# A change to a kernel

A Trainium2 kernel in Tile for eight cores. Each change is traced through the code before it is run; then its result is given, and at the end why.

## The reference

~~~python
import math
import jax, jax.numpy as jnp
from jax import lax
import numpy as np
D_MODEL = 1024
BATCH = 1
SEQ = 1024
DEPTH = 2
N_MIXERS = 2
N_POOL_LAYERS = (DEPTH + 1) // 2
N_MLSTM_LAYERS = DEPTH // 2
POOL_WINDOWS = (2, 4, 8, 16)
N_POOL_GROUPS = len(POOL_WINDOWS)
POOL_GROUP_DIM = D_MODEL // N_POOL_GROUPS
N_HEADS = 4
DV = D_MODEL // N_HEADS
DQK = DV // 2
CHUNK = 64
QK_W = N_HEADS * DQK
V_W = N_HEADS * DV
MLSTM_IN_W = 2 * QK_W + 2 * V_W + 2 * N_HEADS
D_FF = int(math.ceil(8 * D_MODEL / 3 / 256) * 256)
EPS = 1e-6
kernel_name = "hybrid_pool_mlstm_swiglu_trunk"
def rms_norm(x, g):
    xf = x.astype(jnp.float32)
    y = xf * lax.rsqrt(jnp.mean(xf * xf, axis=-1, keepdims=True) + EPS)
    return y.astype(x.dtype) * g
def pool_mixer(x, w, scale):
    B, S, D = x.shape
    xg = x.reshape(B, S, N_POOL_GROUPS, POOL_GROUP_DIM).astype(jnp.float32)
    cs = jnp.cumsum(xg, axis=1)
    pos = jnp.arange(1, S + 1, dtype=jnp.float32)
    outs = []
    for g, win in enumerate(POOL_WINDOWS):
        c = cs[:, :, g]
        prev = jnp.pad(c[:, :S - win], ((0, 0), (win, 0), (0, 0)))
        cnt = jnp.minimum(pos, float(win))[None, :, None]
        outs.append((c - prev) / cnt)
    pooled = jnp.stack(outs, axis=2) - xg
    y = jnp.einsum('bsgc,gcd->bsgd', pooled.astype(x.dtype), w).reshape(B, S, D)
    return y * scale
def mlstm_chunkwise(q, k, v, i_pre, logf):
    B, H, S, _ = q.shape
    nc = S // CHUNK
    def to_chunks(a):
        a = a.reshape(a.shape[:2] + (nc, CHUNK) + a.shape[3:])
        return jnp.moveaxis(a, 2, 0)
    xs = (to_chunks(q), to_chunks(k), to_chunks(v), to_chunks(i_pre), to_chunks(logf))
    causal = jnp.tril(jnp.ones((CHUNK, CHUNK), dtype=bool))
    def step(carry, inp):
        C, n, m = carry
        qc, kc, vc, ic, fc = inp
        b = jnp.cumsum(fc, axis=-1)
        log_d = b[..., :, None] - b[..., None, :] + ic[..., None, :]
        log_d = jnp.where(causal, log_d, -jnp.inf)
        log_inter = b + m[..., None]
        m_t = jnp.maximum(log_inter, jnp.max(log_d, axis=-1))
        d = jnp.exp(log_d - m_t[..., None])
        inter = jnp.exp(log_inter - m_t)
        s = jnp.einsum('bhtk,bhsk->bhts', qc, kc) * d
        num = inter[..., None] * jnp.einsum('bhtk,bhkv->bhtv', qc, C) \
            + jnp.einsum('bhts,bhsv->bhtv', s, vc)
        den = inter * jnp.einsum('bhtk,bhk->bht', qc, n) + jnp.sum(s, axis=-1)
        h = num / jnp.maximum(jnp.abs(den), jnp.exp(-m_t))[..., None]
        m_new = m_t[..., -1]
        decay = jnp.exp(b[..., -1] + m - m_new)
        w = jnp.exp(b[..., -1:] - b + ic - m_new[..., None])
        kw = kc * w[..., None]
        C_new = decay[..., None, None] * C + jnp.einsum('bhsk,bhsv->bhkv', kw, vc)
        n_new = decay[..., None] * n + jnp.sum(kw, axis=2)
        return (C_new, n_new, m_new), h
    init = (jnp.zeros((B, H, DQK, DV), jnp.float32),
            jnp.zeros((B, H, DQK), jnp.float32),
            jnp.zeros((B, H), jnp.float32))
    _, hs = lax.scan(step, init, xs)
    return jnp.moveaxis(hs, 0, 2).reshape(B, H, S, DV)
def mlstm_mixer(x, w_in, gate_bias, head_norm, w_out):
    B, S, _ = x.shape
    proj = x @ w_in
    q, k, v, o, gates = jnp.split(proj, [QK_W, 2 * QK_W, 2 * QK_W + V_W, 2 * QK_W + 2 * V_W], axis=-1)
    gates = gates.astype(jnp.float32) + gate_bias.astype(jnp.float32)
    i_pre = jnp.transpose(gates[..., :N_HEADS], (0, 2, 1))
    logf = jax.nn.log_sigmoid(jnp.transpose(gates[..., N_HEADS:], (0, 2, 1)))
    def heads(a, d):
        return jnp.transpose(a.reshape(B, S, N_HEADS, d), (0, 2, 1, 3)).astype(jnp.float32)
    qh = heads(q, DQK) * (DQK ** -0.5)
    kh = heads(k, DQK)
    vh = heads(v, DV)
    h = mlstm_chunkwise(qh, kh, vh, i_pre, logf)
    h = jnp.transpose(h, (0, 2, 1, 3))
    h = h * lax.rsqrt(jnp.mean(h * h, axis=-1, keepdims=True) + EPS)
    h = h.reshape(B, S, V_W).astype(x.dtype) * head_norm
    h = h * jax.nn.sigmoid(o)
    return h @ w_out
def swiglu(x, w_in, w_out):
    gu = x @ w_in
    g, u = gu[..., :D_FF], gu[..., D_FF:]
    return (jax.nn.silu(g) * u) @ w_out
def setup_float32(seed: int = 0) -> dict:
    key = jax.random.key(0)
    ks = jax.random.split(key, 16)
    f32 = jnp.float32
    nrm = lambda k, shape, s: jax.random.normal(k, shape, f32) * s
    fgate_bias = jnp.linspace(3.0, 6.0, N_HEADS, dtype=f32)
    gate_bias = jnp.concatenate([
        nrm(ks[6], (N_MLSTM_LAYERS, N_HEADS), 0.1),
        fgate_bias[None, :] + nrm(ks[7], (N_MLSTM_LAYERS, N_HEADS), 0.1)], axis=-1)
    return {
        "x": nrm(ks[0], (BATCH, SEQ, D_MODEL), 1.0),
        "pool_norm": 1.0 + nrm(ks[1], (N_POOL_LAYERS, D_MODEL), 0.02),
        "pool_w": nrm(ks[2], (N_POOL_LAYERS, N_POOL_GROUPS, POOL_GROUP_DIM, POOL_GROUP_DIM), POOL_GROUP_DIM ** -0.5),
        "pool_scale": 0.5 + nrm(ks[3], (N_POOL_LAYERS, D_MODEL), 0.05),
        "mlstm_norm": 1.0 + nrm(ks[4], (N_MLSTM_LAYERS, D_MODEL), 0.02),
        "mlstm_w_in": nrm(ks[5], (N_MLSTM_LAYERS, D_MODEL, MLSTM_IN_W), D_MODEL ** -0.5),
        "mlstm_gate_bias": gate_bias,
        "mlstm_head_norm": 1.0 + nrm(ks[8], (N_MLSTM_LAYERS, V_W), 0.02),
        "mlstm_w_out": nrm(ks[9], (N_MLSTM_LAYERS, V_W, D_MODEL), V_W ** -0.5),
        "ffn_norm": 1.0 + nrm(ks[10], (DEPTH, D_MODEL), 0.02),
        "ffn_w_in": nrm(ks[11], (DEPTH, D_MODEL, 2 * D_FF), D_MODEL ** -0.5),
        "ffn_w_out": nrm(ks[12], (DEPTH, D_FF, D_MODEL), D_FF ** -0.5),
        "final_norm": 1.0 + nrm(ks[13], (D_MODEL,), 0.02),
    }
def reference_float32(x, pool_norm, pool_w, pool_scale, mlstm_norm, mlstm_w_in, mlstm_gate_bias,
              mlstm_head_norm, mlstm_w_out, ffn_norm, ffn_w_in, ffn_w_out, final_norm):
    h = x
    for i in range(DEPTH):
        j = i // N_MIXERS
        if i % N_MIXERS == 0:
            h = h + pool_mixer(rms_norm(h, pool_norm[j]), pool_w[j], pool_scale[j])
        else:
            h = h + mlstm_mixer(rms_norm(h, mlstm_norm[j]), mlstm_w_in[j], mlstm_gate_bias[j],
                                mlstm_head_norm[j], mlstm_w_out[j])
        h = h + swiglu(rms_norm(h, ffn_norm[i]), ffn_w_in[i], ffn_w_out[i])
    return rms_norm(h, final_norm)
_drawn_inputs = setup_float32
def setup_float32(seed=0):
    import zlib
    import numpy as np
    out = dict(_drawn_inputs(seed))
    spreads = {}
    factors = {'pool_norm': 4.416, 'mlstm_norm': 3.206, 'mlstm_head_norm': 6.903, 'final_norm': 2.741}
    for name, (base, spread) in spreads.items():
        noise = np.random.default_rng([zlib.crc32(name.encode()), seed]).standard_normal(out[name].shape)
        drawn = base * np.exp(spread * noise) if base else spread * noise
        out[name] = __import__('jax').numpy.asarray(drawn.astype(out[name].dtype))
    for name, factor in factors.items():
        out[name] = (out[name] * factor).astype(out[name].dtype)
    return out
def setup_inputs():
    return {k: jnp.asarray(v).astype(jnp.bfloat16) for k, v in setup_float32(0).items()}
def reference(**inputs):
    out = reference_float32(**{k: v.astype(jnp.float32) for k, v in inputs.items()})
    return jax.tree.map(lambda v: v.astype(jnp.bfloat16), out)
~~~

## The kernel

This version passes the check below. Parts that the changes do not touch are left out, as marked.

~~~python
import numpy as np
import ml_dtypes
import concourse.bass as bass
from concourse import mybir
from concourse.libnrt import (
    PhysicalAddress,
    get_dma_mask_from_physical,
    logical_to_physical_core_id,
)
F32 = mybir.dt.float32
BF16 = mybir.dt.bfloat16
ACTF = mybir.ActivationFunctionType
ALU = mybir.AluOpType
AX = mybir.AxisListType
POOL = mybir.EngineType.Pool
D = 1024
KB = 8
T = 256
DFF = 2816
FH = DFF // 2
NF = FH // 128
WINS = (2, 4, 8, 16)
EPS = 1e-6
BIG = 1e30
LNEXP = "natural_log_exp_and_others"
CHUNKS = ((0, 2), (2, 3), (5, 3), (8, 3))
# ... lines 27 to 33 stand in the diff
def _band_tables():
    band = np.zeros((4, 128, 4, 144), np.float32)
    band1 = np.zeros((128, 4, 128), np.float32)
    halo = np.zeros((4, 128, 4, 16), np.float32)
    for g, w in enumerate(WINS):
        for p in range(4):
            for t in range(T):
                cnt = min(p * T + t + 1, w)
                for s in range(max(t - w + 1, -16), t + 1):
                    v = 1.0 / cnt if p * T + s >= 0 else 0.0
                    if s == t:
# ... lines 45 to 63 left out
def _bounce(phys, dst):
    pa = PhysicalAddress.from_phys(dst)
    return pa, get_dma_mask_from_physical(phys, dst)
def kernel(tc, ins, outs):
    nc = tc.nc
    out = outs[0]
    pid = nc.partition_id()
    par = pid % 2
    pr = pid // 2
# ... lines 73 to 86 left out
    with ExitStack() as es:
        es.enter_context(tc.manual_schedule(engines={mybir.EngineType.PE, mybir.EngineType.Activation, mybir.EngineType.DVE}))
        const = es.enter_context(tc.tile_pool(name="const", bufs=1))
        wpool = es.enter_context(tc.tile_pool(name="wts", bufs=1))
        act_p = es.enter_context(tc.tile_pool(name="acts", bufs=1))
        work = es.enter_context(tc.tile_pool(name="work", bufs=3))
        ps = es.enter_context(tc.tile_pool(name="psum", bufs=1, space=bass.MemoryType.PSUM))
        def bank(dt=F32):
            return ps.tile([128, 512 if dt == F32 else 1024], dt, name="bank", tag="bank", bufs=8)
        SYNC = mybir.DependencyInfo(mybir.DependencyClass.Sync, mybir.DependencyReason.DATA)
        x = ins["x"]
        identb = const.tile([128, 128], BF16, name="identb")
# ... lines 99 to 104 left out
        pw = wpool.tile([128, 4, 2, 256], BF16, name="pw", tag="pw")
        vrow2 = const.tile([12, 128], BF16, name="vrow2")
        vsrc = ((vrow, 0, "pool_norm", 8), (vrow, 8, "ffn_norm", 16), (vrow2, 0, "mlstm_norm", 8), (vrow2, 8, "mlstm_head_norm", 4))
        def vload(eng, i):
            t_, r0, nm, n = vsrc[i]
            eng.dma_start(t_[r0 : r0 + n, :], ins[nm][:, :].rearrange("l (r c) -> (l r) c", c=128))
        pws = ins["pool_w"][0].rearrange("g (cb p) d -> p g cb d", p=128)
        pws_ = act_p.tile([128, 4, 2, 256], BF16, name="pws", tag="fin")
        sbc = act_p.tile([128, D], BF16, name="sbc", tag="fsb")
        ones1 = const.tile([128, 128], BF16, name="ones1")
        nc.vector.memset(ones1[:], 1.0)
        wrm = const.tile([128, 512], BF16, name="wrm")
        nc.vector.memset(wrm[:], 0.0)
        nc.vector.memset(xh[:], 0.0)
        nc.sync.dma_start(xb[:, 0, :], x[0, bass.ds(pr * T, 128), :])
        nc.scalar.dma_start(xh[0:16, :], x[0, bass.ds((pr * T + (D - 16)) % D, 16), :])
        nc.scalar.dma_start(identb[:], ident_d[:, :])
        vload(nc.scalar, 0)
        nc.scalar.preload_act_table_set(LNEXP)
        nc.sync.dma_start(xb[:, 1, :], x[0, bass.ds(pr * T + 128, 128), :])
        nc.gpsimd.dma_start(bandh[:], halo_d[bass.ds(pr, 1), :, :].rearrange("o s (g t) -> s (o g) t", g=4))
        nc.sync.dma_start(band[:], band_d[bass.ds(pr, 1), :, :].rearrange("o s (g t) -> s (o g) t", g=4))
        vload(nc.gpsimd, 1)
        nc.sync.dma_start(band1[:], band1_d[:, :].rearrange("s (g t) -> s g t", g=4))
        for i in range(2):
            nc.sync.dma_start(pw[:, i * 2 : i * 2 + 2], pws[:, i * 2 : i * 2 + 2])
            if i == 0:
                nc.sync.dma_start(sbc[:], ins["pool_scale"][0, :].partition_broadcast(128))
        loads = []
        depth_now = [4]
        def wload(dst, src):
            depth = depth_now[0]
            inst = nc.sync.dma_start(dst, src)
            if len(loads) >= depth:
                tc.add_manual_dep(inst.ins, loads[-depth].ins.name, SYNC, reason="few loads in flight")
            loads.append(inst)
        w_in = ins["ffn_w_in"]
        w_out = ins["ffn_w_out"]
        wi = [[None] * 4 for _ in range(2)]
        wo = [[None] * 4 for _ in range(2)]
        def load_ffn(l, small_loads=None):
            for c, (b0, nb) in enumerate(CHUNKS):
                n = nb * 128
                tg = wpool.tile([128, KB, n], BF16, name=f"wg{l}{c}", tag=f"wg{c}")
                tu = wpool.tile([128, KB, n], BF16, name=f"wu{l}{c}", tag=f"wu{c}")
                for kh in range(2):
                    for t_, off in ((tg, 0), (tu, DFF)):
                        src = w_in[l, :, bass.ds(par * FH + (off + b0 * 128), n)].rearrange("(kb p) n -> p kb n", p=128)
                        wload(t_[:, kh * 4 : kh * 4 + 4, :], src[:, kh * 4 : kh * 4 + 4, :])
                wi[l][c] = (tg, tu)
# ... lines 155 to 173 stand in the diff
            vload(nc.sync, 2)
            vload(nc.sync, 3)
            nc.sync.dma_start(tabs[:], tab_d[:, :].rearrange("p (a t) -> p a t", a=3))
            nc.sync.dma_start(gb[:, 0:2], ins["mlstm_gate_bias"][0, bass.ds(par * 2, 2)].partition_broadcast(128))
            nc.sync.dma_start(gb[:, 2:4], ins["mlstm_gate_bias"][0, bass.ds(par * 2 + 4, 2)].partition_broadcast(128))
# ... lines 179 to 186 stand in the diff
        nc.sync.dma_start(wgt[:, :, 0:2], cols(par * 2 + 3072, 2))
        nc.sync.dma_start(wgt[:, :, 2:4], cols(par * 2 + 3076, 2))
# ... lines 189 to 196 stand in the diff
        wmo_src = ins["mlstm_w_out"][0].rearrange("(b p) d -> p b d", p=128)
# ... lines 198 to 204 stand in the diff
        nc.vector.memset(epsb[:], EPS)
        lneps = const.tile([128, 1], F32, name="lneps")
        nc.vector.memset(lneps[:], float(np.log(EPS)))
        ones_d = const.tile([128, 128], BF16, name="ones_d")
        nc.vector.memset(ones_d[:], 1.0 / D)
        ones_h = const.tile([128, 128], BF16, name="ones_h")
        nc.vector.memset(ones_h[:], 1.0 / 256)
        onesf = const.tile([128, 128], F32, name="onesf")
        nc.vector.memset(onesf[:], 1.0)
        zer = const.tile([128, 128], F32, name="zer")
        nc.vector.memset(zer[:], 0.0)
        def keep_warm(n):
            wps = bank()
# ... lines 218 to 220 left out
        junk = [act_p.tile([128, 512], BF16, name=f"junk{i}", tag=("yo", "yo1")[i]) for i in range(2)]
        ssv = const.tile([128, 4], F32, name="ssv")
        nc.vector.memset(ssv[:], 1.0)
        rs = const.tile([128, 4], F32, name="rs")
        def ssq_split(src, np_, c):
            nc.scalar.activation(junk[0][0:np_, :], src[:, 0:512], ACTF.Square, accum_out=ssq[0:np_, c : c + 1])
            nc.vector.scalar_tensor_tensor(
                junk[1][0:np_, :], src[:, 512:D], 1.0, src[:, 512:D], op0=ALU.mult, op1=ALU.mult, accum_out=ssv[0:np_, c : c + 1]
            )
        def rstd_small(dst, src):
            nc.scalar.activation(dst, src, ACTF.Ln, scale=1.0 / D, bias=epsb[:])
            nc.scalar.activation(dst, dst, ACTF.Exp, scale=-0.5)
        def transposes(b):
            xp = bank(BF16)
            for j in range(KB):
                nc.tensor.transpose(xp[:, j * 128 : (j + 1) * 128], xb[:, b, j * 128 : (j + 1) * 128], identb[:])
            return xp
        yps = [bank() for _ in range(4)]
        for b in range(2):
            for j in range(KB):
                nc.tensor.matmul(
                    yps[j // 2][:, (j % 2) * T + b * 128 : (j % 2) * T + (b + 1) * 128],
                    lhsT=xb[:, b, j * 128 : (j + 1) * 128],
                    rhs=identb[:],
                    start=b == 0 and j % 2 == 0,
                    stop=False,
                    skip_group_check=True,
                )
        vps = bank(BF16)
        nc.tensor.transpose(vps[:, 0:24], vrow[:], identb[0:24, 0:24])
# ... lines 251 to 254 left out
        nc.vector.tensor_tensor(ssq[:, 0:3], ssq[:, 0:3], ssv[:, 0:3], op=ALU.add)
        rstd_small(rs[:, 0:3], ssq[:, 0:3])
        bs0 = act_p.tile([128, 4, 144], BF16, name="bs0", tag="qI")
        bs1 = const.tile([128, 4, 128], BF16, name="bs1")
        bsh = const.tile([128, 4, 16], BF16, name="bsh")
        nc.vector.tensor_scalar(bs0[:], band[:], rs[:, 0:1], None, op0=ALU.mult)
        nc.scalar.activation(bsh[:], bandh[:], ACTF.Copy, scale=rs[:, 1:2])
        nc.vector.tensor_scalar(bs1[:], band1[:], rs[:, 2:3], None, op0=ALU.mult)
        vec = const.tile([128, 24], F32, name="vec")
        vec2 = const.tile([128, 12], F32, name="vec2")
        g_pool, g_ml, g_f = vec[:, 0:8], vec2[:, 0:8], (vec[:, 8:16], vec[:, 16:24])
        hn = vec2[:, 8:12]
# ... lines 267 to 273 stand in the diff
            for cb in range(2):
                j = g * 2 + cb
                o = pp[:, cb * T : (cb + 1) * T]
                js = slice(j * 128, (j + 1) * 128)
                nc.tensor.matmul(o[:, 0:144], lhsT=xb[:, 0, js], rhs=bs0[:, g, :], start=True, stop=False, skip_group_check=True)
                nc.tensor.matmul(o[:, 128:256], lhsT=xb[:, 1, js], rhs=bs1[:, g, :], start=False, stop=False, skip_group_check=True)
                nc.tensor.matmul(o[:, 0:16], lhsT=xh[:, js], rhs=bsh[:, g, :], start=False, stop=True, skip_group_check=True)
            for cb in range(2):
                j = g * 2 + cb
                if g % 2:
                    nc.vector.tensor_scalar(pooled[:, j, :], pp[:, cb * T : (cb + 1) * T], g_pool[:, j : j + 1], None, op0=ALU.mult)
                else:
                    nc.scalar.activation(pooled[:, j, :], pp[:, cb * T : (cb + 1) * T], ACTF.Copy, scale=g_pool[:, j : j + 1])
        def square(src, n):
            sq = work.tile([128, 512], BF16, name="sq", tag="sq", bufs=4)
            sq = sq[:].rearrange("p (j t) -> p j t", j=n)
            nc.scalar.activation(sq, src, ACTF.Square)
            return sq
        def norm_mm(sqp, sqs, n0, n1):
            n = n1 - n0
            for jj in range(n):
                nc.tensor.matmul(sqp, lhsT=ones_d[:], rhs=sqs[:, jj, :], start=n0 + jj == 0, stop=n0 + jj == KB - 1)
        def rstd(sqp, n):
            rb = work.tile([128, n], F32, name="rb", tag=f"rb{n}", bufs=2)
            nc.scalar.activation(rb[:], sqp, ACTF.Ln, bias=epsb[:])
            nc.scalar.activation(rb[:], rb[:], ACTF.Exp, scale=-0.5)
            return rb
        def scale_h(xn, gv, rb, hs):
            for j in range(KB):
                nc.vector.scalar_tensor_tensor(
                    xn[:, j, hs], hT[:, j, hs], gv[:, j : j + 1], rb[:], op0=ALU.mult, op1=ALU.mult
                )
        sqs = []
        def pool_mix(g):
            yp = yps[g]
            for db in range(2):
                o = yp[:, db * T : (db + 1) * T]
                for cb in range(2):
                    nc.tensor.matmul(
                        o, lhsT=pws_[:, g, cb, db * 128 : (db + 1) * 128], rhs=pooled[:, g * 2 + cb, :], start=False, stop=cb == 1, skip_group_check=True
                    )
            hq = hT[:, g * 2 : g * 2 + 2, :]
            yv = yp[:].rearrange("p (j t) -> p j t", j=2)
            sq = work.tile([128, 512], BF16, name="sq", tag="sq", bufs=4)
            sqv = sq[:].rearrange("p (j t) -> p j t", j=2)
            if g % 2 == 0:
                nc.vector.tensor_copy(hq, yv)
                nc.vector.tensor_tensor(sqv, hq, hq, op=ALU.mult)
            else:
                nc.scalar.copy(hq, yv)
# ... lines 324 to 334 left out
        def ffn0_mm(gus, fs, hs, by_k):
# ... lines 336 to 339 left out
            for f, half, k in order:
                c, i = fblk[f]
                nc.tensor.matmul(
# ... lines 343 to 347 left out
                    skip_group_check=True,
                )
        def ffn0_act(gu, f):
            sg = work.tile([128, T], F32, name="sg", tag="sg", bufs=2)
            nc.scalar.activation(sg[:], gu[:, 0:T], ACTF.Silu)
            nc.vector.tensor_tensor(a0[:, f, :], gu[:, T : 2 * T], sg[:], op=ALU.mult)
        for g in range(4):
            eng = nc.vector if g < 2 else nc.gpsimd
# ... lines 356 to 371 left out
        rv0 = act_p.tile([128, 2, 2, 512], BF16, name="rv0", tag="rv0")
# ... lines 373 to 375 left out
        def pair_send(cc, pieces):
            for arm in tc.SwitchCoreId([POOL], n=128):
                dst = arm.pa.phys ^ 1
                assert dst == logical_to_physical_core_id(arm.logical ^ 1, 0, trn_type="TRN2")
                pa, mask = _bounce(arm.pa.phys, dst)
                inc = bin(mask).count("1")
                for rv_, sd, sem in pieces:
                    sd = sd(arm.logical % 2) if callable(sd) else sd
                    rv_ = rv_(arm.logical % 2) if callable(rv_) else rv_
                    cc.remote_dma(rv_, sd, remote_sem=sem, pid=pa.pnc, routing_id=pa.rid, dma_engine_mask=mask)
            return inc
        def quad_send(cc, src, dst, sem):
            for arm in tc.SwitchCoreId([POOL], n=128):
# ... lines 389 to 397 left out
                for k in range(3):
                    pa, _ = _bounce(arm.pa.phys, dsts[k])
                    transfers.append(
                        bass.RemoteDMATransfer(
                            dma_engine_mask=masks[k],
                            srcs=[src],
                            dsts=[bass.Dst(dst[:, k, :], rid=pa.rid, pnc=pa.pnc, write_sem=sem.sem)],
# ... lines 405 to 407 left out
                inc = sum(bin(m).count("1") for m in masks.values())
                cc.remote_dma_fused(transfers)
            cc.wait_inc(sem, inc, acquire=[dst])
        def out_half(mm, hf, hook1=None, hook2=None):
            hs = HS[hf]
# ... lines 413 to 423 left out
        def send_half(cc, rv, hf, sems):
            inc = pair_send(cc, [(rv[:, hf, dq, :], sb[:, hf, dq, :], sems[hf * 2 + dq]) for dq in range(2)])
            for dq in range(2):
                cc.wait_inc(sems[hf * 2 + dq], inc, acquire=[rv[:, hf, dq, :]])
        def recv_half(rv, hf):
            hs = HS[hf]
# ... lines 430 to 436 left out
        with tc.collective(replica_groups=GROUPS, shared_outs=shared, sems=10, alternate_barrier_sems=True) as cc:
# ... lines 438 to 455 left out
            st = {}
# ... lines 457 to 460 left out
            send_half(cc, rv0, 0, cc.sems[0:4])
# ... lines 462 to 467 left out
            send_half(cc, rv0, 1, cc.sems[0:4])
# ... lines 469 to 491 left out
            def v_mm(tb, vp, k0, k1):
                for k in range(k0, k1):
                    nc.tensor.matmul(vp[:], lhsT=xm[:, k, HS[tb]], rhs=wv[:, k, :], start=k == 0, stop=k == KB - 1)
                if k1 == KB:
                    nc.scalar.copy(vt[:, tb, :], vp[:])
# ... lines 497 to 502 left out
            def bcasts(tb):
                bb = bank()
# ... lines 505 to 511 left out
                for h in range(2):
                    init = Ml[:, h, 127:128] if tb else -BIG
                    nc.vector.tensor_tensor_scan(Ml[:, h, HS[tb]], bv[:, 1, h, :], zer[:], init, op0=ALU.max, op1=ALU.add)
                nc.scalar.copy(Bb[:, :, HS[tb]], bv[:, 0])
            def proj_T(w, nb, hs):
                o = bank()
                for b in range(nb):
                    for k in range(KB):
                        nc.tensor.matmul(
                            o[:, b * 128 : (b + 1) * 128], lhsT=w[:, k, b * 128 : (b + 1) * 128], rhs=xm[:, k, hs], start=k == 0, stop=k == KB - 1
                        )
                return o[:, 0 : nb * 128].rearrange("p (b t) -> p b t", b=nb)
            def proj_k(tb):
                o = proj_T(wk, 2, HS[tb])
                nc.vector.tensor_copy(kT[:, :, HS[tb]], o)
            def proj_q(tb):
                o = proj_T(wq, 2, HS[tb])
                nc.scalar.activation(qT[:, :, HS[tb]], o, ACTF.Copy, scale=float(128**-0.5))
            def gate_ln(tb):
                nc.scalar.activation(og[:, tb], og[:, tb], ACTF.Ln, bias=1.0)
                nc.scalar.activation(og[:, tb], og[:, tb], ACTF.Exp, scale=-1.0)
            def gate_hn(tb):
                for b in range(4):
                    nc.vector.tensor_scalar(og[:, tb, b, :], og[:, tb, b, :], hn[:, b : b + 1], None, op0=ALU.mult)
            vp = bank()
            gates(0, vp)
            nc.scalar.copy(vt[:, 0, :], vp[:])
            proj_k(0)
            r1 = recv_half(rv0, 1)
            cums(0)
# ... lines 542 to 549 stand in the diff
            nc.scalar.activation(og[:, 0], op0, ACTF.Exp, scale=-1.0)
            cums(1)
            vp = bank()
            v_mm(1, vp, 0, 2)
            bcasts(1)
            sc = act_p.tile([128, 4], F32, name="sc")
            nc.vector.tensor_copy(sc[:, 2:4], Ml[:, :, T - 1])
            nc.vector.tensor_copy(sc[:, 0:2], Bb[:, :, T - 1])
            quad_send(cc, sc[:], scv[:], cc.sems[8])
            nam = work.tile([128, 2], F32, name="nam", bufs=1)
            nc.vector.tensor_scalar(nam[:], sc[:, 2:4], -1.0, None, op0=ALU.mult)
            wst = work.tile([128, 2, 2], F32, name="wst", bufs=1)
            for h in range(2):
                nc.scalar.activation(wst[:, :, h], atok[:, :, h], ACTF.Exp, bias=nam[:, h : h + 1])
            v_mm(1, vp, 2, KB)
            gate_ln(0)
            kw = act_p.tile([128, 2, 2, 128], BF16, name="kw", tag="kw")
            ktp = bank(BF16)
            for tb in range(2):
                for h in range(2):
                    i = tb * 2 + h
                    nc.tensor.transpose(ktp[:, i * 128 : (i + 1) * 128], kT[:, h, HS[tb]], identb[:])
            for tb in range(2):
                for h in range(2):
                    i = tb * 2 + h
                    nc.vector.tensor_scalar(kw[:, tb, h, :], ktp[:, i * 128 : (i + 1) * 128], wst[:, tb, h : h + 1], None, op0=ALU.mult)
            proj_q(1)
            msg = act_p.tile([128, 520], BF16, name="msg")
            nc.vector.memset(msg[:, 514:520], 0.0)
            mview = lambda t_: t_.rearrange("p (h d) -> p h d", h=2)
            cps, nps = bank(), bank()
            for h in range(2):
                for tb in range(2):
                    nc.tensor.matmul(
                        cps[:, h * 256 : (h + 1) * 256], lhsT=kw[:, tb, h, :], rhs=vt[:, tb, h * 256 : (h + 1) * 256], start=tb == 0, stop=tb == 1
                    )
                for tb in range(2):
                    nc.tensor.matmul(nps[:, h : h + 1], lhsT=kw[:, tb, h, :], rhs=ones1[:, 0:1], start=tb == 0, stop=tb == 1)
# ... lines 588 to 593 stand in the diff
                nc.vector.scalar_tensor_tensor(A0[:, h, :], Ml[:, h, HS[0]], atok[:, 0, h : h + 1], maskbig, op0=ALU.subtract, op1=ALU.max)
            nc.scalar.activation(A0[:], A0[:], ACTF.Exp, scale=-1.0)
            for h in range(2):
                nc.vector.tensor_scalar(A1[:, h, 0, :], Ml[:, h, HS[1]], atok[:, 0, h : h + 1], 0.0, op0=ALU.subtract, op1=ALU.max)
                nc.vector.scalar_tensor_tensor(A1[:, h, 1, :], Ml[:, h, HS[1]], atok[:, 1, h : h + 1], maskbig, op0=ALU.subtract, op1=ALU.max)
            gate_hn(0)
            op1 = proj_T(wog, 4, HS[1])
            btot = scv[:, :, 0:2].rearrange("p k h -> p h k")
            amax = scv[:, :, 2:4].rearrange("p k h -> p h k")
            e4 = work.tile([128, 2, 4], F32, name="e4", bufs=1)
            pr4 = work.tile([128, 2, 4, 3], F32, name="pr4", bufs=1)
            nc.vector.tensor_tensor(
# ... lines 606 to 608 left out
                op=ALU.mult,
            )
            nc.vector.tensor_reduce(e4[:], pr4[:], axis=AX.X, op=ALU.add)
            nc.vector.tensor_tensor(e4[:, :, 0:3], e4[:, :, 0:3], amax, op=ALU.add)
            nc.vector.tensor_tensor(e4[:], e4[:], coef[:, 12:16].unsqueeze(1).to_broadcast([128, 2, 4]), op=ALU.add)
            mprev = work.tile([128, 2], F32, name="mprev", bufs=1)
            nc.vector.tensor_reduce(mprev[:], e4[:], axis=AX.X, op=ALU.max)
            nc.vector.tensor_tensor(e4[:], e4[:], mprev[:].unsqueeze(2).to_broadcast([128, 2, 4]), op=ALU.subtract)
            dn = work.tile([128, 2, T], F32, name="dn", bufs=1)
            dp = work.tile([128, 2, T], F32, name="dp", bufs=1)
            cM = act_p.tile([128, 2, T], BF16, name="cM")
            inter = act_p.tile([128, 2, 3, 128], BF16, name="inter")
            em = work.tile([128, 2, T], F32, name="em", bufs=1)
            qI = act_p.tile([128, 2, 3, T], BF16, name="qI", tag="qI")
            qS = act_p.tile([128, 2, T], BF16, name="qS")
            P0 = act_p.tile([128, 2, 128], BF16, name="P0")
            P1 = act_p.tile([128, 2, 2, 128], BF16, name="P1")
            Ss = [bank(), bank()]
            def decay(hf):
                hs = HS[hf]
                for h in range(2):
                    nc.vector.tensor_scalar(dn[:, h, hs], Ml[:, h, hs], mprev[:, h : h + 1], 0.0, op0=ALU.subtract, op1=ALU.min)
                nc.scalar.activation(cM[:, :, hs], dn[:, :, hs], ACTF.Exp)
                for h in range(2):
                    nc.vector.tensor_scalar(dp[:, h, hs], Ml[:, h, hs], mprev[:, h : h + 1], 0.0, op0=ALU.subtract, op1=ALU.max)
                nc.vector.tensor_tensor(qS[:, :, hs], qT[:, :, hs], cM[:, :, hs], op=ALU.mult)
            def decay_in(hf, h):
                for k in range(3):
                    nc.scalar.activation(inter[:, h, k, :], dp[:, h, HS[hf]], ACTF.Exp, bias=e4[:, h, k : k + 1], scale=-1.0)
            def scores(hf):
                hs = HS[hf]
                S = Ss[hf]
                nb = hf + 1
# ... lines 642 to 650 left out
            def emax(hf):
                hs = HS[hf]
# ... lines 653 to 669 left out
            def numden(hf):
                hs = HS[hf]
# ... lines 672 to 682 left out
                for h in range(2):
                    for k in range(3):
# ... lines 685 to 689 left out
                        nc.tensor.matmul(
# ... lines 691 to 695 left out
                            skip_group_check=True,
# ... lines 697 to 699 left out
            def post_a(hf, num, den):
                sqn = work.tile([128, 512], BF16, name="sqn", tag="sq", bufs=4)
                nc.scalar.activation(sqn[:], num[:], ACTF.Square)
                d2 = work.tile([128, 256], F32, name="d2", tag="d2", bufs=2)
                nc.scalar.activation(d2[:], den[:, 0:256], ACTF.Square, scale=float(EPS**0.5))
                for h in range(2):
                    for dv in range(2):
                        i = h * 2 + dv
                        nc.tensor.matmul(
                            den[:, 256 + h * 128 : 384 + h * 128], lhsT=ones_h[:], rhs=sqn[:, i * 128 : (i + 1) * 128], start=dv == 0, stop=dv == 1, skip_group_check=True
                        )
                return d2
            nos = [work.tile([128, 512], F32, name=f"no{i}", tag=("no", "dn")[i], bufs=1) for i in range(2)]
            def post_b(hf, num, den, d2):
                dv2 = d2[:].rearrange("p (h t) -> p h t", h=2)
                nc.vector.tensor_tensor(dv2, dv2, em[:, :, HS[hf]], op=ALU.max)
                nc.vector.tensor_tensor(d2[:], d2[:], den[:, 256:512], op=ALU.add)
                nc.scalar.activation(d2[:], d2[:], ACTF.Ln)
                nc.scalar.activation(d2[:], d2[:], ACTF.Exp, scale=-0.5)
                nc.vector.tensor_tensor(nos[hf][:], num[:], og[:, hf].rearrange("p b t -> p (b t)"), op=ALU.mult)
            def post_c(hf, d2):
                nc.vector.tensor_tensor(
                    gT[:, :, HS[hf]].rearrange("p (h v) t -> p h v t", h=2),
                    nos[hf][:].rearrange("p (h v t) -> p h v t", h=2, v=2),
                    d2[:].rearrange("p (h t) -> p h t", h=2).unsqueeze(2).to_broadcast([128, 2, 2, 128]),
                    op=ALU.mult,
# ... lines 726 to 737 left out
            def mm_ml(j, o, hs):
                for b in range(4):
                    nc.tensor.matmul(o, lhsT=wmo[:, b, j * 128 : (j + 1) * 128], rhs=gT[:, b, hs], start=b == 0, stop=b == 3)
            xn1 = act_p.tile([128, KB, T], BF16, name="xn1", tag="xn")
            out_half(mm_ml, 0)
            send_half(cc, rv1, 0, cc.sems[4:8])
            nd1 = numden(1)
            d21 = post_a(1, *nd1)
            r0 = recv_half(rv1, 0)
            keep_warm(3)
            norm_half(r0, 0, xn1, g_f[1])
# ... lines 749 to 757 stand in the diff
                for k in range(KB):
                    for f in range(f0, f0 + n):
                        c, i = fblk[f]
                        for half in range(2):
                            o = gu[:, half * 256 + (f - f0) * 128 : half * 256 + (f - f0 + 1) * 128]
                            nc.tensor.matmul(
                                o,
                                lhsT=wi[1][c][half][:, k, i * 128 : (i + 1) * 128],
                                rhs=xn1[:, k, HS[tb]],
                                start=k == 0 and half == 0 and f == f0,
                                stop=k == KB - 1,
                                skip_group_check=True,
                            )
                return gu, n
            def in_act(tb, f0, gu, n):
# ... lines 773 to 779 stand in the diff
            post_c(1, d21)
# ... lines 781 to 831 stand in the diff
                r = lg % 8
                dst = logical_to_physical_core_id(lg - r, node, trn_type="TRN2")
# ... lines 834 to 871 stand in the diff
~~~

## The check

Each version is built for the chip and then run in the instruction-level simulator with its race detector on. The run must end, and the outputs must be finite and agree with the reference within bounds. A version can fail by a data race, a semaphore race, a deadlock, NaN or inf, wrong values, a read of memory that it has not written, or a refusal by the build. The simulator fills memory that was never written with NaN and refuses most reads of bytes that still belong to an earlier tile. Tile gives a tile its slot at its first write; tiles of one tag take their slots in the order in which the code first writes them, while other ready work may be reordered; a deadlock over slots is found when the kernel is built.

## Change 1, to the kernel above

~~~diff
--- before.py
+++ after.py
@@ -27,7 +27,6 @@
 GROUPS = [list(range(8))]
 def input_shard_spec():
     return {
-        "ffn_w_out": (None, "hbm", None),
         "mlstm_w_out": (None, "hbm", None),
         "mlstm_head_norm": (None, "hbm"),
     }
@@ -155,19 +154,25 @@
                 if c == 2 and small_loads:
                     small_loads()
             for c, (b0, nb) in enumerate(CHUNKS):
-                t_ = wpool.tile([128, nb, D], BF16, name=f"wo{l}{c}", tag=f"wo{c}")
-                src = w_out[l, b0 * 128 : (b0 + nb) * 128, :].rearrange("(fb p) d -> p fb d", p=128)
-                for i in range(0, nb, 2):
-                    e = min(i + 2, nb)
-                    wload(t_[:, i:e, :], src[:, i:e, :])
-                wo[l][c] = t_
+                t_ = wo[l][c] = wpool.tile([128, nb, D], BF16, name=f"wo{l}{c}", tag=f"wo{c}")
+                if l == 0:
+                    src = w_out[0, bass.ds(par * FH + b0 * 128, nb * 128), :].rearrange("(fb p) d -> p fb d", p=128)
+                    for i in range(0, nb, 2):
+                        e = min(i + 2, nb)
+                        wload(t_[:, i:e, :], src[:, i:e, :])
+            if l:
+                for w in range(2):
+                    off = par * FH if w == 0 else FH - par * FH
+                    for c, (b0, nb) in enumerate(CHUNKS):
+                        src = w_out[1, bass.ds(off + b0 * 128, nb * 128), bass.ds(par * 512, 512)].rearrange("(fb p) d -> p fb d", p=128)
+                        wload(wo[l][c][:, :, w * 512 : (w + 1) * 512], src)
         wm = ins["mlstm_w_in"]
         wgt = wpool.tile([128, KB, 4], BF16, name="wgt")
         tabs = const.tile([128, 3, 128], F32, name="tabs")
         tri, maskbig, identf = tabs[:, 0, :], tabs[:, 1, :], tabs[:, 2, :]
         gb = const.tile([128, 4], BF16, name="gb")
         coef = const.tile([128, 16], F32, name="coef")
-        gfin = const.tile([128, D], BF16, name="gfin")
+        gfin = const.tile([128, 512], BF16, name="gfin")
         def cols(off, n):
             return wm[0, :, bass.ds(off, n)].rearrange("(kb p) n -> p kb n", p=128)
         def small_loads():
@@ -179,8 +184,8 @@
             nc.sync.dma_start(coef[:], coef_d[bass.ds(pr, 1), :].flatten().partition_broadcast(128))
         load_ffn(0, small_loads)
         depth_now[0] = 3
-        wk = wpool.tile([128, KB, 256], BF16, name="wk")
-        wq = wpool.tile([128, KB, 256], BF16, name="wq")
+        wkq = wpool.tile([128, KB, 512], BF16, name="wkq", tag="wkq")
+        wk, wq = wkq[:, :, 0:256], wkq[:, :, 256:512]
         wvo = wpool.tile([128, KB, 1024], BF16, name="wvo", tag="wvo")
         wv, wog = wvo[:, :, 0:512], wvo[:, :, 512:1024]
         wmo = wpool.tile([128, 4, D], BF16, name="wmo")
@@ -189,8 +194,8 @@
         for kh in range(2):
             ks = slice(kh * 4, kh * 4 + 4)
             wload(wv[:, ks], cols(par * 512 + 1024, 512)[:, ks])
-        wload(wk[:], cols(par * 256 + 512, 256))
-        wload(wq[:], cols(par * 256, 256))
+        wload(wk, cols(par * 256 + 512, 256))
+        wload(wq, cols(par * 256, 256))
         for kh in range(2):
             ks = slice(kh * 4, kh * 4 + 4)
             wload(wog[:, ks], cols(par * 512 + 2048, 512)[:, ks])
@@ -198,7 +203,7 @@
         for kh in range(2):
             wload(wmo[:, kh * 2 : kh * 2 + 2], wmo_src[:, kh * 2 : kh * 2 + 2])
         load_ffn(1)
-        nc.sync.dma_start(gfin[:], ins["final_norm"][:].partition_broadcast(128))
+        nc.sync.dma_start(gfin[:], ins["final_norm"][bass.ds(par * 512, 512)].partition_broadcast(128))
         ssq = const.tile([128, 4], F32, name="ssq")
         nc.vector.memset(ssq[:], 1.0)
         epsb = const.tile([128, 1], F32, name="epsb")
@@ -267,7 +272,7 @@
         nc.vector.tensor_copy(vec[:], vps[:, 0:24])
         HS = (slice(0, 128), slice(128, 256))
         ALLT = slice(0, T)
-        hT = act_p.tile([128, KB, T], F32, name="hT")
+        hT = act_p.tile([128, KB, T], F32, name="hT", tag="hT")
         pooled = act_p.tile([128, KB, T], BF16, name="pooled", tag="sb")
         def pool_band(g):
             pp = bank()
@@ -542,8 +547,6 @@
             proj_q(0)
             norm_half(r1, 1, xm, g_ml)
             bcasts(0)
-            frv = act_p.tile([128, 2, D], BF16, name="frv", tag="rv0")
-            nc.gpsimd.memset(frv[:], 0.0)
             op0 = proj_T(wog, 4, HS[0])
             gates(1)
             proj_k(1)
@@ -588,6 +591,11 @@
             nc.scalar.copy(mview(msg[:, 0:514])[:, :, 0:256], mview(cps[:]))
             nc.scalar.copy(mview(msg[:, 0:514])[:, :, 256], nps[:, 0:2])
             quad_send(cc, msg[:], rcv[:], cc.sems[9])
+            gat = [wpool.tile([128, 8, 2, 129], F32, name=f"gat{i}", tag=("wvo", "wkq")[i]) for i in range(2)]
+            a1r = act_p.tile([128, 2, NF, 128], BF16, name="a1r", tag="a1r")
+            for t_ in (gat[1], gat[0]):
+                nc.gpsimd.memset(t_[:], 0.0)
+            nc.gpsimd.memset(a1r[:], 0.0)
             A0 = work.tile([128, 2, 128], F32, name="A0", bufs=1)
             A1 = work.tile([128, 2, 2, 128], F32, name="A1", bufs=1)
             for h in range(2):
@@ -749,9 +757,9 @@
             keep_warm(3)
             gate_ln(1)
             emax(1)
-            hb = wpool.tile([128, KB, T], BF16, name="hb", tag="pw")
+            hb = wpool.tile([128, 4, T], BF16, name="hb", tag="pw")
             FS = list(range(0, NF, 2))
-            a1 = act_p.tile([128, NF, T], BF16, name="a1", tag="ffa")
+            a1 = act_p.tile([128, 2, NF, 128], BF16, name="a1", tag="ffa")
             def in_mm(tb, f0):
                 gu = bank()
                 n = min(2, NF - f0)
@@ -773,7 +781,7 @@
                 sg = work.tile([128, T], F32, name="sg", tag="sg", bufs=2)
                 nc.scalar.activation(sg[:, 0 : n * 128], gu[:, 0 : n * 128], ACTF.Silu)
                 v = lambda ap: ap.rearrange("p (a t) -> p a t", a=n)
-                nc.vector.tensor_tensor(a1[:, f0 : f0 + n, HS[tb]], v(gu[:, 256 : 256 + n * 128]), v(sg[:, 0 : n * 128]), op=ALU.mult)
+                nc.vector.tensor_tensor(a1[:, tb, f0 : f0 + n, :], v(gu[:, 256 : 256 + n * 128]), v(sg[:, 0 : n * 128]), op=ALU.mult)
             g0 = in_mm(0, 0)
             gate_hn(1)
             post_b(1, *nd1, d21)
@@ -781,51 +789,40 @@
             g1 = in_mm(0, 2)
             out_half(mm_ml, 1)
             send_half(cc, rv1, 1, cc.sems[4:8])
-            nc.scalar.activation(hb[:, :, HS[0]], hT[:, :, HS[0]], ACTF.Copy, scale=0.5)
+            nc.scalar.copy(hb[:, :, HS[0]], hT[:, bass.ds(par * 4, 4), HS[0]])
             in_act(0, 0, *g0)
             in_act(0, 2, *g1)
-        gat = wpool.tile([128, 4, 2, D], BF16, name="gat", tag="wvo")
-        fsb = act_p.tile([128, 2, D], BF16, name="fsb", tag="fsb")
-        fin = [act_p.tile([128, D], F32, name=f"fin{i}", tag=("fin", "fin1")[i]) for i in range(2)]
-        fss = work.tile([128, 4], F32, name="fss", bufs=1)
-        def out_mm(tb, half):
-            fo = bank()
-            hs = slice(half * 512, (half + 1) * 512)
-            for jj in range(4):
-                nc.tensor.matmul(
-                    fo[:, jj * 128 : (jj + 1) * 128], lhsT=hb[:, half * 4 + jj, HS[tb]], rhs=identb[:], start=jj == 0, stop=False, skip_group_check=True
-                )
+        fy = act_p.tile([128, 2, 2, 129], F32, name="fy")
+        fout = act_p.tile([128, 4, D], BF16, name="fout", tag="hT")
+        fss = work.tile([128, 2, 4], F32, name="fss", bufs=1)
+        PIECES = ((0, 4), (4, 8), (8, NF))
+        def a_send(cc, tb, i):
+            f0, f1 = PIECES[i]
+            sem = cc.sems[tb * 3 + i]
+            inc = pair_send(cc, [(a1r[:, tb, f0:f1, :], a1[:, tb, f0:f1, :], sem)])
+            cc.wait_inc(sem, inc, acquire=[a1r[:, tb, f0:f1, :]])
+        def out_res(tb, fo):
+            for q in range(2):
+                for jj in range(2):
+                    nc.tensor.matmul(
+                        fo[q][:, jj * 128 : (jj + 1) * 128], lhsT=hb[:, q * 2 + jj, HS[tb]], rhs=identb[:], start=jj == 0, stop=False, skip_group_check=True
+                    )
+        def out_mm(tb, fo, w, q, src):
             for f, (c, i) in enumerate(fblk):
                 nc.tensor.matmul(
-                    fo[:], lhsT=a1[:, f, HS[tb]], rhs=wo[1][c][:, i, hs], start=False, stop=f == NF - 1, skip_group_check=True
+                    fo[q][:, 0:256],
+                    lhsT=src[:, tb, f, :],
+                    rhs=wo[1][c][:, i, w * 512 + q * 256 : w * 512 + (q + 1) * 256],
+                    start=False,
+                    stop=w == 1 and f == NF - 1,
+                    skip_group_check=True,
                 )
-            nc.scalar.copy(fsb[:, tb, hs], fo[:])
-            return fo
-        def own(t_, p_, *idx):
-            return t_[(slice(64 * p_, 64 * p_ + 64),) + idx]
-        def fsend(cc, tb, sems):
-            pieces = []
-            for half in range(2):
-                hs = slice(half * 512, (half + 1) * 512)
-                pieces.append((lambda p_, hs=hs: own(frv, 1 - p_, tb, hs), lambda p_, hs=hs: own(fsb, 1 - p_, tb, hs), sems[half]))
-            inc = pair_send(cc, pieces)
-            for half in range(2):
-                cc.wait_inc(sems[half], inc, acquire=[frv[:, tb, half * 512 : (half + 1) * 512]])
-        def fadd(tb, half, fo):
-            hs = slice(half * 512, (half + 1) * 512)
-            nc.vector.tensor_tensor(fin[tb][:, hs], fo[:], frv[:, tb, hs], op=ALU.add)
-            fsq = work.tile([128, 512], BF16, name="fsq", tag="sq", bufs=4)
-            nc.scalar.activation(fsq[:], fin[tb][:, hs], ACTF.Square, accum_out=fss[:, tb * 2 + half : tb * 2 + half + 1])
-            nc.vector.tensor_tensor(fin[tb][:, hs], fin[tb][:, hs], gfin[:, hs], op=ALU.mult)
-        def fnorm(tb):
-            fs = fss[:, tb * 2 : tb * 2 + 1]
-            nc.vector.tensor_tensor(fs, fs, fss[:, tb * 2 + 1 : tb * 2 + 2], op=ALU.add)
-            rstd_small(fs, fs)
-            yo = act_p.tile([128, D], BF16, name="yo", tag=("yo", "yo1")[tb])
-            nc.vector.tensor_scalar(yo[:, 0:640], fin[tb][:, 0:640], fs, None, op0=ALU.mult)
-            nc.scalar.activation(yo[:, 640:D], fin[tb][:, 640:D], ACTF.Copy, scale=fs)
-            return yo
-        def gather(cc, tb, yo, sems):
+        def evict(tb, fo, q):
+            junk = work.tile([128, 512], BF16, name="fsq", tag="sq", bufs=4)
+            ss = fy[:, tb, q, 128:129]
+            nc.scalar.activation(junk[:, 0:256], fo[q][:, 0:256], ACTF.Square, accum_out=ss)
+            nc.vector.tensor_tensor(fy[:, tb, q, 0:128].bitcast(BF16), fo[q][:, 0:256], gfin[:, q * 256 : (q + 1) * 256], op=ALU.mult)
+        def g_send(cc, tb, q):
             for arm in tc.SwitchCoreId([POOL], n=512):
                 node = arm.node_id_4 & 1
                 lg = arm.logical
@@ -834,38 +831,51 @@
                 src = int(arm) % 128
                 pa, mask = _bounce(src, dst)
                 m = sum(1 << e for e in [e for e in range(16) if mask >> e & 1][:8])
-                cc.remote_dma(
-                    own(gat, r % 2, r // 2, tb, slice(0, D)), own(yo, r % 2, slice(0, D)), remote_sem=sems[r // 2], pid=pa.pnc, routing_id=pa.rid, dma_engine_mask=m
-                )
-                if r == 0:
-                    for s in range(4):
-                        cc.wait_inc(sems[s], 16, acquire=[gat[:, s, tb, :]])
+                cc.remote_dma(gat[tb][:, r, q, :], fy[:, tb, q, :], remote_sem=cc.sems[6 + tb], pid=pa.pnc, routing_id=pa.rid, dma_engine_mask=m)
+        def g_wait(cc, tb):
+            for arm in tc.SwitchCoreId([POOL], n=512):
+                if arm.logical % 8 == 0:
+                    cc.wait_inc(cc.sems[6 + tb], 8 * 2 * 8, acquire=[gat[tb][:]])
+        def final(tb):
+            g = gat[tb][:].bitcast(BF16).rearrange("p (s w) q c -> p s w q c", w=2)
+            st = fss[:, tb, :]
+            nc.vector.tensor_reduce(st, gat[tb][:, :, :, 128].rearrange("p (s w) q -> p s (w q)", w=2), axis=AX.X, op=ALU.add)
+            rstd_small(st, st)
             for s in range(4):
-                eng = nc.sync if s % 2 == 0 else nc.sync
-                eng.dma_start(out[0, (s * 2 + tb) * 128 : (s * 2 + tb + 1) * 128, :], gat[:, s, tb, :], cond=pid == 0)
-        with tc.collective(replica_groups=GROUPS, shared_outs=[frv[:], gat[:]], sems=12, alternate_barrier_sems=True) as cc:
+                o = fout[:, s, :].rearrange("p (w q c) -> p w q c", w=2, q=2)
+                nc.vector.tensor_scalar(o[:, 0], g[:, s, 0, :, 0:256], fss[:, tb, s : s + 1], None, op0=ALU.mult)
+                nc.scalar.activation(o[:, 1], g[:, s, 1, :, 0:256], ACTF.Copy, scale=fss[:, tb, s : s + 1])
+                nc.sync.dma_start(out[0, (s * 2 + tb) * 128 : (s * 2 + tb + 1) * 128, :], fout[:, s, :], cond=pid == 0)
+        with tc.collective(replica_groups=GROUPS, shared_outs=[a1r[:], gat[0][:], gat[1][:]], sems=8, alternate_barrier_sems=True) as cc:
+            a_send(cc, 0, 0)
             g2, g3, g4 = in_mm(0, 4), in_mm(0, 6), in_mm(0, 8)
             nc.scalar.preload_act_table_set(LNEXP)
             r1 = recv_half(rv1, 1)
             norm_half(r1, 1, xn1, g_f[1])
             in_act(0, 4, *g2)
             in_act(0, 6, *g3)
+            a_send(cc, 0, 1)
             in_act(0, 8, *g4)
             in_act(0, 10, *in_mm(0, 10))
-            nc.scalar.activation(hb[:, :, HS[1]], hT[:, :, HS[1]], ACTF.Copy, scale=0.5)
-            fo = [out_mm(0, half) for half in range(2)]
-            fsend(cc, 0, cc.sems[0:2])
+            a_send(cc, 0, 2)
+            nc.scalar.copy(hb[:, :, HS[1]], hT[:, bass.ds(par * 4, 4), HS[1]])
+            def out_block(tb):
+                fo = [bank(), bank()]
+                out_res(tb, fo)
+                for q in range(2):
+                    out_mm(tb, fo, 0, q, a1)
+                for q in range(2):
+                    out_mm(tb, fo, 1, q, a1r)
+                    evict(tb, fo, q)
+                    g_send(cc, tb, q)
+            out_block(0)
             for n_, f0 in enumerate(FS):
-                g_ = in_mm(1, f0)
-                if n_ in (1, 2):
-                    fadd(0, n_ - 1, fo[n_ - 1])
-                in_act(1, f0, *g_)
+                in_act(1, f0, *in_mm(1, f0))
+                if n_ in (1, 3, 5):
+                    a_send(cc, 1, n_ // 2)
             nc.scalar.preload_act_table_set(LNEXP)
-            yo = fnorm(0)
-            gather(cc, 0, yo, cc.sems[4:8])
-            fo = [out_mm(1, half) for half in range(2)]
-            fsend(cc, 1, cc.sems[2:4])
-            for half in range(2):
-                fadd(1, half, fo[half])
-            yo = fnorm(1)
-            gather(cc, 1, yo, cc.sems[8:12])
+            g_wait(cc, 0)
+            final(0)
+            out_block(1)
+            g_wait(cc, 1)
+            final(1)
~~~

### Trace

1. The diff, in order.
   - The shard entry for `ffn_w_out` goes.
   - `load_ffn` loads layer 0 rows at `par * FH`. It loads layer 1 as two 512-column halves `w`, into the same `wo{c}` slots.
   - `gfin` becomes [128, 512].
   - `wk` and `wq` become views of `wkq`.
   - `hT` gets a tag.
   - `frv` goes.
   - `gat[0]`, `gat[1]` (tags `wvo`, `wkq`) and `a1r` are created and zeroed in the first collective.
   - `hb` is halved and read from `hT` with a register offset.
   - `a1` becomes [128, 2, 11, 128].
   - The tail becomes exchange of activations, full contraction for 512 columns, and a gather of `fy` to core 0, with 8 semaphores.

2. Weight indices. The full `ffn_w_out` is [2, 2816, 1024]. Layer 0 reads `bass.ds(par * FH + b0 * 128, nb * 128)`. For par 1 and the last chunk that is 1408+1024 = 2432, length 384, ending at 2816, which is in bounds. For layer 1, w=0 starts at `par * FH` and w=1 at `FH - par * FH`: par 0 gives 0 and 1408, par 1 gives 1408 and 0. Own rows therefore sit in columns 0:512 of the tile and the partner's in 512:1024, both holding output columns `par * 512`. `out_mm` reads `w * 512 + q * 256` with `a1` for w=0 and `a1r` for w=1, which is the same mapping. Every byte of `wo[1][c]` is written before use.

3. Does anyone read `wvo` after `gat[0]` takes its slot? The memset loop is written before `op1 = proj_T(wog, 4, HS[1])`, and `wog` is a view of `wvo`. The slot goes to `gat[0]` at its first write, and the release of `wvo` covers all accessors, `op1` included, so the Pool memset is held until those matmuls. Could that close a cycle? PE work up to `op1` needs `xm`, banks freed by ACT and DVE evictions, and `wog`; none of it needs a Pool instruction written after the memset. Pool is not among the manual engines. No cycle is formed.

4. `gat[1]` uses `wkq`. The readers `proj_k(0)`, `proj_k(1)`, `proj_q(0)` and `proj_q(1)` are all written earlier. Size: 8·2·129·4 = 8256 bytes against 8192, and a tag takes its largest tile, so the slot grows by 64.

5. Space changes per partition: +64 (`wkq`), +5632 (`a1r`), +2064 (`fy`), +16 (`fss`), against −1024 (`gfin`), −2048 (`fsb` slot), −4096 (`fin1`), and −1024 each for `yo` and `yo1`. The net is about −1.4 KiB. `fout` is 4·1024·2 = 8192, equal to `hT` at 8·256·4. Space closes.

6. `fout` takes the slot of `hT`. The last printed readers of `hT` are `norm_half(r1, 1, ...)` and the `hb` copy for `HS[1]`. Both precede `final(0)`, where `fout` is first written, so the slot is free by then.

7. The operand `hT[:, bass.ds(par * 4, 4), HS[0]]` has a register offset on ScalarE, in the free dimension. Partitions still come from dim 0. ScalarE's queue already evaluates `pr * T` for `xh`, so the core id is available there. The blocks par·4..par·4+3 are columns par·512 onwards, matching the columns of the partial sums. The scale goes from 0.5 to 1, since only one core now adds the residual for a column. That is consistent.

8. Activation pieces. `a_send(0, 0)` sends f 0..3, written by `in_act(0, 0)` and `in_act(0, 2)`. `a_send(0, 1)` follows `in_act(0, 6)`, so f 4..7 are ready. `a_send(0, 2)` follows `in_act(0, 10)`, so f 8..10 are ready. For tb=1 the trips n_ = 1, 3, 5 have finished f 3, 7 and 10, and `n_ // 2` gives 0, 1, 2. Semaphores are 0..5, one send and one wait each. The peer's zeroing of `a1r` precedes the second collective, which lists it in `shared_outs`; the remote write follows that entry. Each side sends before it waits, so the pair cannot block itself.

9. PSUM in `out_block`. For each q, `out_res` starts with jj=0, which clears the bank's bits. jj=1 has start False on clear bits and overwrites columns 128:256. Then 22 matmuls accumulate over 0:256. There is one group per bank, and the two banks are separate slots. `evict` reads a bank from ACT and DVE; the same-bank pair is serialized by the framework. DVE has one PSUM input and one SBUF input, which is legal.

10. `fy`. ACT puts the square sum in element 128; DVE fills 0:128 as 256 bf16 values. All 129 words are written before `g_send` of that q. As fp32 bits, a pair of finite bf16 values is not NaN, and the transfer keeps its dtype.

11. Do different increments meet the gather wait early? For `cc.sems[6 + tb]` there are 8 senders, two q each, 8 engines each: 128. The wait is `8 * 2 * 8` = 128. The Trainium skill's DMA page warns that two transfers sharing a semaphore make an intermediate value meaningless; here only the full total is waited for, so it closes. The increment of one per engine agrees with the old gather, where two senders of 8 engines met 16. The highest index used is 7 of 8.

12. Cores with r ≠ 0 have no wait in `g_wait`, and nobody writes their `gat`. They read the memset zeros; `Ln` then sees EPS through `epsb`, which is finite, and their output DMA is conditioned off. On core 0 all eight r and both q are written.

13. Order on the engines: core 0's `final(0)` holds ACT and DVE until every core's `g_send(0, q)`. Those need only `out_block(0)` and the tb=0 exchange, both already sent by core 0. Pool's `g_wait(0)` comes after `a_send(1, 2)`, so core 1 is not starved. No cycle.

14. `final` indices: rank r = s·2 + w. The reduce over (w q) merges with step 129, four terms per s, giving the whole 1024-wide sum. The column is w·512 + q·256 + c, and the row is (s·2+tb)·128. `rstd_small` scales by 1/D. The extra bf16 rounding before the rstd is small. `final(1)` rewriting `fout` waits for the earlier output DMAs, tracked as write after read.

15. Weighing: no printed line fails. The riskiest accesses are the `gat[0]` memset in the slot of `wvo` before `op1` in code, closed by the release over all accessors, and the register-offset ScalarE read of `hT`, legal as a free-dimension offset. The inner workings of the collective and of near-empty switch arms are not printed. The forecast is a pass.

Verdict before the run: it passes the check (chance of passing: 75 in 100).

### Result

The version passed the check.

## Why change 1 passed

A near version produced NaN or inf:

~~~text
concourse.bass_interp.WorkerFailure: Worker process crashed during simulation: 1 (exit code 1), 2 (exit code 1), 3 (exit code 1), 4 (exit code 1), 5 (exit code 1), 6 (exit code 1), 7 (exit code 1), 8 (exit code 1)
Worker 1 raised bass_rust.NonfiniteError: fy_2816 has 1 nan elements, 0.0030281007751937986%
(The other workers' errors are in this exception's `raised`, and on stderr.)
~~~

From that version to this one:

~~~diff
--- before.py
+++ after.py
@@ -592,5 +592,5 @@
             nc.scalar.copy(mview(msg[:, 0:514])[:, :, 256], nps[:, 0:2])
             quad_send(cc, msg[:], rcv[:], cc.sems[9])
-            gat = [wpool.tile([128, 8, 2, 258], BF16, name=f"gat{i}", tag=("wvo", "wkq")[i]) for i in range(2)]
+            gat = [wpool.tile([128, 8, 2, 129], F32, name=f"gat{i}", tag=("wvo", "wkq")[i]) for i in range(2)]
             a1r = act_p.tile([128, 2, NF, 128], BF16, name="a1r", tag="a1r")
             for t_ in (gat[1], gat[0]):
@@ -793,5 +793,5 @@
             in_act(0, 0, *g0)
             in_act(0, 2, *g1)
-        fy = act_p.tile([128, 2, 2, 258], BF16, name="fy")
+        fy = act_p.tile([128, 2, 2, 129], F32, name="fy")
         fout = act_p.tile([128, 4, D], BF16, name="fout", tag="hT")
         fss = work.tile([128, 2, 4], F32, name="fss", bufs=1)
@@ -820,7 +820,7 @@
         def evict(tb, fo, q):
             junk = work.tile([128, 512], BF16, name="fsq", tag="sq", bufs=4)
-            ss = fy[:, tb, q, 256:258].bitcast(F32)
+            ss = fy[:, tb, q, 128:129]
             nc.scalar.activation(junk[:, 0:256], fo[q][:, 0:256], ACTF.Square, accum_out=ss)
-            nc.vector.tensor_tensor(fy[:, tb, q, 0:256], fo[q][:, 0:256], gfin[:, q * 256 : (q + 1) * 256], op=ALU.mult)
+            nc.vector.tensor_tensor(fy[:, tb, q, 0:128].bitcast(BF16), fo[q][:, 0:256], gfin[:, q * 256 : (q + 1) * 256], op=ALU.mult)
         def g_send(cc, tb, q):
             for arm in tc.SwitchCoreId([POOL], n=512):
@@ -838,7 +838,7 @@
                     cc.wait_inc(cc.sems[6 + tb], 8 * 2 * 8, acquire=[gat[tb][:]])
         def final(tb):
-            g = gat[tb][:].rearrange("p (s w) q c -> p s w q c", w=2)
+            g = gat[tb][:].bitcast(BF16).rearrange("p (s w) q c -> p s w q c", w=2)
             st = fss[:, tb, :]
-            nc.vector.tensor_reduce(st, gat[tb][:, :, :, 256:258].bitcast(F32).rearrange("p (s w) q c -> p s (w q c)", w=2), axis=AX.X, op=ALU.add)
+            nc.vector.tensor_reduce(st, gat[tb][:, :, :, 128].rearrange("p (s w) q -> p s (w q)", w=2), axis=AX.X, op=ALU.add)
             rstd_small(st, st)
             for s in range(4):
~~~

The place that could most easily have broken is the sharing of one buffer, `fy`, by bf16 data and an fp32 square sum. The near version declared `fy` as bf16 [128, 2, 2, 258] and put the sum in `fy[:, tb, q, 256:258].bitcast(F32)`. The low half of a finite fp32 word is arbitrary mantissa bits; read as bf16 it is NaN when its exponent field is all ones and its fraction is not zero.

The message fits: one element at 0.00302810…% means 33024 elements, which is 128 · 258, one `fy[:, tb, q, :]` slice. That the read was the `remote_dma` source in `g_send` is likely; the message names only the tensor.

The passing version declares `fy` and `gat` as F32 with 129 words, and in `fy` it bitcasts only words 0:128 to bf16. Two finite bf16 values seen as one fp32 word take the exponent of the upper one, so the word is finite; word 128 is the sum itself. On the receiving side the bf16 view `g` is read only at `0:256`, so the sum's halves are never read as bf16.

The rule, that a finite check follows the dtype of the view, is inferred from the message's element count and from the run that passed; the message does not state it. The near version moved the same bytes and read the sum back as F32, so harm on a chip looks unlikely; not run.

The trace in hindsight. The forecast was right. Step 10 decided it: "a pair of finite bf16 values is not NaN" is the property on which the near version and this one differ. It did not spell out the opposite reading, the sum word as two bf16 values, which `0:256` in `final` avoids. Steps 8 and 13 reach true conclusions by a false reason: they treat `cc.wait_inc` as a wait that can hold Pool or block the pair. As called here it only declares a count and itself holds no engine; this core's later accesses to the buffers in `acquire=`, such as the read of `gat[tb]` in `final`, wait for it. In step 12, the cores with r ≠ 0 announce nothing in their own arm, but the join pads their total up to core 0's 128, so their reads in `final` do not hang. The space net recounts to 7776 − 9216 = −1440 bytes, and the gather total to 8 · 2 · 8 = 128.

Steps 3 and 6 rest partly on left-out bodies (`gates`, `norm_half`), and step 8 on the unprinted collective entry. Step 14's "small" rounding was a guess. The pass settles these doubts for the simulator.

To carry over. When a change packs an fp32 value into a buffer with bf16 data, check that each instruction or transfer reads every word through a dtype under which its bits are finite: bf16 pairs are safe as fp32, while an fp32 word need not be safe as bf16.
